# A change to a kernel

A Trainium2 kernel in raw Bass. Each change is traced through the code before it is run; then its result is given, and at the end why.

## The inputs

From the reference program:

~~~python
D_MODEL = 1024
BATCH = 1
SEQ = 256
DEPTH = 2
CONV_CH = 512
N_HEADS = 8
HEAD_DIM = 64
ATTN_CH = N_HEADS * HEAD_DIM
D_MIX = CONV_CH + ATTN_CH
D_IN = 2 * CONV_CH + 3 * ATTN_CH
CONV_K = 31
GRID_W = 64
WIN_R = 8
WIN_C = 16
Q_CB = 16
N_CB = GRID_W // Q_CB
BAND_C = Q_CB + WIN_C
D_FF = 2816
N_EXPERTS = 8
TOP_K = 2
D_FF_EXPERT = 3584
MOE_BLK = 128
N_DENSE = (DEPTH + 1) // 2
N_MOE = DEPTH // 2
D_PLE = 256
LN_EPS = 1e-5
DEEPNORM_ALPHA = (2.0 * DEPTH) ** 0.25
DEEPNORM_BETA = (8.0 * DEPTH) ** -0.25
CTX_LEN = 256
ATT_HEADS = 8
ATT_KV_HEADS = 2
ATT_HEAD_DIM = 64
ATT_WIDTH = ATT_HEADS * ATT_HEAD_DIM
KV_WIDTH = ATT_KV_HEADS * ATT_HEAD_DIM
WINDOW = 128
BLOCK = 128
ROPE_BASE = 10000.0
M_HEADS = 4
M_HEAD_DIM = 128
M_WIDTH = M_HEADS * M_HEAD_DIM
CONV_K_2 = 5
CHUNK = 128
N_DIR = 2
MIX_WIDTH = ATT_WIDTH + M_WIDTH
EPS = 1e-6
IN_COLS = 2 * ATT_WIDTH + 2 * KV_WIDTH + 5 * M_WIDTH + 2 * N_DIR * M_HEADS
_drawn_inputs = setup_inputs
def setup_inputs(seed=0):
    out = dict(first_inputs(seed))
    for name, value in second_inputs(seed + 1).items():
        if name != "x":
            out[name + "_2"] = value
    return out
def setup_inputs(seed=0):
    import zlib
    import numpy as np
    out = dict(_drawn_inputs(seed))
    spreads = {}
    factors = {'b_in': 4.811,
     'conv_b': 4.771,
     'conv_ln_g': 8.0,
     'conv_ln_b': 8.0,
     'rpb': 8.0,
     'ple_gate_b': 8.0,
     'b_ada_2': 5.401,
     'norm_g_2': 8.0,
     'conv_b_2': 176.654,
     'sink_2': 8.0,
     'head_g_2': 8.0,
     'final_g_2': 23.657}
    for name, (base, spread) in spreads.items():
        noise = np.random.default_rng([zlib.crc32(name.encode()), seed]).standard_normal(out[name].shape)
        drawn = base * np.exp(spread * noise) if base else spread * noise
        out[name] = __import__('jax').numpy.asarray(drawn.astype(out[name].dtype))
    for name, factor in factors.items():
        out[name] = (out[name] * factor).astype(out[name].dtype)
    return out
~~~

## The kernel

This version passes the check below. Parts that the changes do not touch are left out, as marked.

~~~python
from contextlib import ExitStack
import numpy as np
import concourse.bass as bass
from concourse import mybir
F32 = mybir.dt.float32
ALU = mybir.AluOpType
ACT = mybir.ActivationFunctionType
AX = mybir.AxisListType
P = 128
T = 256
TT = T // P
D = 1024
KC = D // P
DEPTH = 2
# ... lines 15 to 23 left out
D_FF = 2816
EXPERTS = 8
# ... lines 26 to 28 left out
ALPHA = (2.0 * DEPTH) ** 0.25
# ... lines 30 to 37 left out
GW = UC // KC
SLOTS = 6
MOE_SLOTS = 12
GROUPS_DENSE = D_FF // GW
GROUPS_EXPERT = D_FFE // GW
UNITS_IN = 10
UNITS_ADA = 3 * D // GW
UNITS_OUT = D // GW
# ... lines 46 to 59 stand in the diff
OUTS = [n for n in NORMS if not n.startswith("conv")]
def moe_order():
    for n in range(STEPS + 1):
        c, i = divmod(n, 3)
        if n < STEPS:
            for k in range(2):
                for r in (1 + n // GROUPS_EXPERT, 5 + n // GROUPS_EXPERT):
                    yield r, 3 * (n % GROUPS_EXPERT) + k
        if i == 0:
            if c:
                yield 4, 3 * (c - 1) + 2
            if c < CELLS:
                yield 0, 3 * c
                yield 0, 3 * c + 1
        elif i == 1:
            yield 4, 3 * c
            yield 4, 3 * c + 1
            yield 0, 3 * c + 2
# ... lines 78 to 83 stand in the diff
        if n < MOE_START:
            slot = n % SLOTS
        elif n < MOE_END:
            slot = (n - MOE_START) % MOE_SLOTS
        else:
            slot = (n - MOE_END) % SLOTS
        count, last = had.get(slot, (0, -1))
# ... lines 91 to 105 left out
def param_columns():
    c = Columns()
    c.add("ln_in_g", KC), c.add("ln_in_b", KC)
    for l in range(DEPTH):
        for name, n in (("b_a", CC), ("b_g", CC), ("b_q", CC), ("b_k", CC), ("conv_w", CC * CONV_K),
                        ("conv_b", CC), ("conv_ln_g", CC), ("conv_ln_b", CC), ("b_out", KC), ("ln1_g", KC),
                        ("ln1_b", KC), ("ple_gate_b", KC), ("ln2_g", KC), ("ln2_b", KC), ("b_v", CONV_CH),
# ... lines 113 to 127 left out
PC, CN = param_columns(), const_columns()
def build(nc, weights, params, consts, x_t, ctx_t, p_t, rel, out):
    with ExitStack() as ctx:
# ... lines 131 to 133 left out
        par = sb("par", [P, PC.n])
        con = sb("con", [P, CN.n])
        xc = sb("xc", [P, KC, 2 * T])
        small = sb("small", [P, 400])
        crowded = ctx.enter_context(nc.sbuf_tensor("crowded", [P, EXPERTS + 1], mybir.dt.int32))
# ... lines 139 to 141 left out
        def carver(space, limit):
            at = [0]
            def carve(*shape):
                n = int(np.prod(shape))
                v = space[:, at[0]:at[0] + n]
                at[0] += n
                assert at[0] <= limit, at[0]
                names = "abcd"[:len(shape)]
                if len(shape) > 1:
                    v = v.rearrange(f"p ({' '.join(names)}) -> p {' '.join(names)}",
                                    **{k: s for k, s in zip(names[1:], shape[1:])})
                return v
            return carve
        cut = carver(small, 400)
# ... lines 156 to 165 left out
        cut = carver(work, WORK)
        cen, sq = cut(KC, T), cut(KC, T)
        res, mix1, ple = cut(KC, T), cut(KC, T), cut(KC, T)
        h_tok = cut(TT, D)
# ... lines 170 to 173 left out
        p_sb = cut(DEPTH, 2, T)
        act_sb, silu_sb = cut(2, 2, T), cut(2, 2, T)
        cond_row = cut(2, T)
        std1, rstd1, sig_sb = cut(T), cut(T), cut(2, T)
# ... lines 178 to 181 left out
        def slot_view(slot):
            return ring[:, slot, :] if slot < SLOTS else extra[slot - SLOTS]
# ... lines 184 to 197 stand in the diff
        slot_of, gate, counts = by_expert[:, 0:2], by_expert[:, 2:4], by_expert[:, 5]
        cut = carver(work, WORK)
# ... lines 200 to 222 left out
        cut = carver(work[:, pre_at:pre_at + 8 * 2 * SEG2], 8 * 2 * SEG2)
        amask, decay = cut(8, P), cut(8, P)
        num, first_inter_s = cut(M_HEADS, M_DH + 1), cut(M_HEADS, M_DH + 1)
        cut = carver(work[:, aq_at:aq_at + 2560], 2560)
# ... lines 227 to 229 left out
        inter_s = (first_inter_s, last_inter_s)
        names = """weights_used inputs_loaded late_loaded rel_loaded rel_ready out_stored
# ... lines 232 to 238 stand in the diff
            first_silu first_weighted first_act first_added little_copied little_silu little_act little_added
            late_gates late_row late_row_out late_h late_silu late_weighted late_act late_down late_added
# ... lines 241 to 250 left out
        bank_full = [ctx.enter_context(nc.semaphore(f"bank_full{i}")) for i in range(8)]
# ... lines 252 to 257 left out
        def normk(name):
            return NORMS.index(name) + 1
        def chunks_of(name):
            return CC if name.startswith("conv") else KC
        def before(name):
            return sum(chunks_of(n) for n in NORMS[:NORMS.index(name)])
        def outk(name, chunk=KC - 1):
            return OUTS.index(name) * KC + chunk + 1
        def source(name, c):
            if name.startswith("ln1"):
                return s["mix_added"], KC * int(name[-1]) + c + 1
# ... lines 269 to 300 left out
        def _(eng):
# ... lines 302 to 304 left out
            release, held = [0], [0]
            def fill(key, bank, read_by):
                if readers[bank] is not None:
                    eng.wait_ge(*readers[bank])
                count[bank] += 1
                placed[key] = (bank, count[bank])
                readers[bank] = read_by
                return ps[:, bank, :]
# ... lines 313 to 320 left out
            def mm(o, lhs, rhs, start, stop, **kw):
                ins = eng.matmul(o, lhs, rhs, start=start, stop=stop, **kw)
                if release[0]:
                    ins.then_inc(s["weights_used"], int(release[0]))
                    release[0] = 0
                return ins
            def norm(name, src, chunks, n, centred=True, bank=0):
                k, base = normk(name), before(name)
# ... lines 329 to 337 left out
                for c in range(chunks):
                    eng.wait_ge(s["norm_squared"], base + c + 1)
                    last = mm(o[:, 0:n], ones, b[:, c, 0:n], c == 0, c == chunks - 1)
                last.then_inc(bank_full[bank + 1], 1)
            fresh = [None]
            def chunk_ready(c):
                if fresh[0] is not None:
                    eng.wait_ge(s["norm_out"], outk(fresh[0], c))
                    if fresh[0].startswith("rms"):
                        eng.wait_ge(s["norm_out_a"], KC * int(fresh[0][-1]) + c + 1)
                    if c == KC - 1:
                        fresh[0] = None
            def features(w, col, o, src, n, kc=KC, wide=GW):
                for c in range(kc):
                    if kc == KC:
                        chunk_ready(c)
                    last = mm(o, w[:, c * wide + col:c * wide + col + P], src[:, c, 0:n], c == 0, c == kc - 1)
                return last
# ... lines 356 to 360 left out
            def block1_projection(l):
                fresh[0] = "in" if l == 0 else "ln2_0"
                for j in range(CC):
# ... lines 364 to 366 left out
                    features(w, P, o[:, T:2 * T], xc, T).then_inc(bank_full[j % 4], 1)
                for j in range(CC):
# ... lines 369 to 371 left out
                    features(w, P, o[:, T:2 * T], xc, T).then_inc(bank_full[4 + j % 4], 1)
                for j in range(2):
# ... lines 374 to 376 left out
                    tokens(w, GW, o[:, T:2 * T], xc, 1).then_inc(bank_full[4 + j], 1)
# ... lines 378 to 430 left out
            def block1_out(l):
                eng.wait_ge(s["conv_mixed"], CC * (l + 1))
                eng.wait_ge(s["nbr_out"], CC * (l + 1))
                for c in range(KC):
# ... lines 435 to 437 left out
                    o = fill(("mix", l, c), b, (s["mix_biased"], KC * l + c + 1))
                    features(w, (c % 2) * P, o[:, 0:T], mix1, T).then_inc(bank_full[b], 1)
            def ple_products(l):
                eng.wait_ge(s["late_loaded"], 16 * N_LATE)
                w = next_unit()
                for c in range(KC):
                    if c % 2 == 0:
                        o = fill(("ple", l, c // 2), 2 + c // 2, (s["ple_copied"], 4 * l + c // 2 + 1))
# ... lines 446 to 453 stand in the diff
                    b = 4 + c % 4
                    o = fill(("pgate", l, c), b, (s["ple_gate"], KC * l + c + 1))
                    features(w, (c % 2) * P, o[:, 0:T], xc, T).then_inc(bank_full[b], 1)
            def router():
                o = fill(("logits",), 0, (s["logits_out"], 1))
                for t in range(TT):
                    for c in range(KC):
                        last = mm(o[:, t * 8:t * 8 + 8], xc[:, c, t * P:t * P + P],
                                  par[:, PC("w_router", c * EXPERTS, EXPERTS)], c == 0, c == KC - 1)
                last.then_inc(bank_full[0], 1)
            def places():
                eng.wait_ge(s["chosen_out"], 1)
                o = fill(("places",), 0, (s["places_out"], 1))
# ... lines 467 to 471 left out
            def turn_tokens():
                for t in range(TT):
                    for half in range(2):
                        b = 2 * t + half
                        o = fill(("htok", t, half), b, (s["h_turned"], b + 1))
                        for c in range(4):
                            last = eng.transpose(o[:, c * P:c * P + P], xc[:, 4 * half + c, t * P:t * P + P], ident)
                        last.then_inc(bank_full[b], 1)
            def moe():
                G = GROUPS_EXPERT
                order = moe_order()
                def take(rank, unit, beside=False):
                    assert next(order) == (rank, unit)
                    return next_unit(beside)
# ... lines 486 to 549 left out
                def first_down(c):
                    eng.wait_ge(s["first_act"], c + 1)
                    w = take(0, 3 * c + 2)
                    for part in range(4):
                        b = 5 + part % 2
                        o = fill(("first_y", c, part), b, (s["first_added"], 4 * c + part + 1))
                        for f in range(2):
                            for k in range(2):
                                at = k * D + (2 * part + f) * P
                                last = mm(o[:, f * T:f * T + T], w[:, at:at + P], act_sb[:, c % 2, k, :], k == 0, k == 1)
                        last.then_inc(bank_full[b], 1)
                def little_up(c):
                    o = fill(("little_h", c), 7, (s["little_copied"], c + 1))
                    for k in range(2):
                        w = take(4, 3 * c + k)
                        for f in range(KC):
                            q = f % 4
                            last = mm(o[COL * q:COL * q + COL, k * GW:(k + 1) * GW], xg[:, f, PAIRS * P:SEL],
# ... lines 568 to 576 left out
                def little_down(c):
                    eng.wait_ge(s["little_act"], c + 1)
                    w = take(4, 3 * c + 2)
                    o = fill(("little_y", c), 7, (s["little_added"], c + 1))
                    for q in range(4):
                        half, k = divmod(q, 2)
# ... lines 583 to 588 stand in the diff
                    final = pair == PAIRS - 1
                    for part in range(4):
                        b = (5, 6, 2, 3)[part] if final else 5 + part % 2
                        o = fill(("scatter", pair, part), b, (s["scattered"], 4 * pair + part + 1))
                        for f in range(2):
                            c = 2 * part + f
                            last = mm(o[:, f * T:f * T + T], y_sb[:, c * P:c * P + P], sel_t[:, pair, :], True, not final)
                            if final:
                                own = slice(64 * (c // 4), 64 * (c // 4) + 64)
                                last = mm(o[:, f * T:f * T + T], little_y[own, (c % 4) * P:(c % 4) * P + P],
                                          sel_t[own, PAIRS, :], False, True)
                        last.then_inc(bank_full[b], 1)
                gather()
                for n in range(STEPS + 1):
# ... lines 603 to 615 left out
                    else:
                        little_fold(c)
                        if c in (5, 9):
# ... lines 619 to 624 stand in the diff
                is_over = eng.value_load(crowded[0:1, EXPERTS:EXPERTS + 1], min_val=0, max_val=1)
                with eng.If(is_over != 0):
                    for r in readers:
                        eng.wait_ge(*r)
                    with eng.Fori(0, EXPERTS - 1) as it:
# ... lines 630 to 632 left out
                        for g in range(G):
                            for k in range(2):
                                eng.wait_ge(late_in[k], 16 * G * it + 16 * (g + 1))
                                for half in range(2):
                                    for c in range(KC):
                                        at = c * GW + half * P
                                        last = eng.matmul(ps[:, 4 + half, k * T:k * T + T], extra[k][:, at:at + P],
                                                          xc[:, c, 0:T], start=c == 0, stop=c == KC - 1)
# ... lines 641 to 645 left out
                            for k in range(2):
                                for f in range(KC):
                                    at = k * D + f * P
# ... lines 649 to 654 left out
            def ffn():
# ... lines 656 to 662 left out
                for g in range(GROUPS_DENSE + 1):
                    if g < GROUPS_DENSE:
# ... lines 665 to 671 left out
                        for c in range(2):
                            features(w, c * P, ps[:, b + c, T:2 * T], xc, T).then_inc(bank_full[b + c], 1)
# ... lines 674 to 688 left out
            def block2_first(l):
                n_q = 2 * T if l == 0 else T
                fresh[0] = f"rms{l}"
                for c in range(CC + 1):
# ... lines 693 to 696 left out
                    features(w, (c % 2) * P, o[:, 0:n], xn, n).then_inc(bank_full[c % 4], 1)
# ... lines 698 to 707 left out
                for c in range(CC):
# ... lines 709 to 711 left out
                    features(w, (c % 2) * P, o[:, 0:n_q], xn, n_q).then_inc(bank_full[c], 1)
# ... lines 713 to 928 left out
            def block2_out_start(l):
                eng.wait_ge(s["att_out"], CC * (l + 1))
                started = []
                for c in range(4):
                    if c % 2 == 0:
                        w = next_unit()
                        if c == 2:
                            release[0] = False
# ... lines 937 to 940 left out
            def block2_out(l, started):
                eng.wait_ge(s["mh_mixed"], 4 if l == 0 else 6)
                for c, (w, o) in enumerate(started):
                    if c == 2:
                        release[0] = True
# ... lines 946 to 953 left out
            norm("in", xc, KC, T)
            for l in range(DEPTH):
# ... lines 956 to 960 left out
                block1_attention(l, filler)
                for _ in filler:
# ... lines 963 to 977 stand in the diff
                norm(f"rms{l}", xc, KC, 2 * T, centred=False)
                block2_first(l)
# ... lines 980 to 984 left out
            norm("final", xc, KC, T, centred=False)
            assert unit_no[0] == UNITS, (unit_no[0], UNITS)
        def tile(eng, *key):
            b, n = placed[key]
            eng.wait_ge(bank_full[b], n)
            return ps[:, b, :]
        @block.sync
        def _(eng):
            eng.dma_start(con[:, 0:CN.early], consts[:, 0:CN.early]).then_inc(s["inputs_loaded"], 16)
            eng.dma_start(xc[:, :, 0:T], x_t).then_inc(s["inputs_loaded"], 16)
            eng.dma_start(par[:, :], params).then_inc(s["inputs_loaded"], 16)
            def load(n, unit):
                slot, _, before = RING[n]
                if before >= 0:
                    eng.wait_ge(s["weights_used"], before + 1)
                eng.dma_start(slot_view(slot), weights[unit]).then_inc(weights_in[slot], 16)
            for n in range(MOE_START):
                load(n, n)
            eng.wait_ge(s["order_out"], 1)
# ... lines 1004 to 1010 stand in the diff
            eng.dma_start(out, cen).then_inc(s["out_stored"], 16)
            eng.wait_ge(s["out_stored"], 16)
# ... lines 1013 to 1027 left out
        def _(eng):
            def norm(name, chunks, n, centred=True, src=None):
                k, base = normk(name), before(name)
                for c in range(chunks):
                    if centred:
                        eng.wait_ge(s["norm_centered"], base + c + 1)
# ... lines 1034 to 1040 left out
                eng.activation(o[:, 0:n], v[:, 0:n], ACT.Sqrt, bias=con[:, CN(eps)], scale=1.0 / (chunks * P))\
# ... lines 1042 to 1066 left out
            def conv_silu(l):
                for j in range(CC):
                    eng.wait_ge(s["norm_scaled"], before(f"conv{l}") + j + 1)
                    eng.activation(mix1[:, j, :], cen[:, j, :], ACT.Silu, bias=par[:, PC(f"conv_ln_b{l}", j)],
                                   scale=par[:, PC(f"conv_ln_g{l}", j)]).then_inc(s["conv_mixed"], 1)
            def block1_attention(l, filler):
                for i in range(HEADS + 4):
# ... lines 1074 to 1078 left out
                    if i < HEADS:
                        k = HEADS * l + i + 1
                        eng.wait_ge(s["nbr_max"], k)
                        for t in range(TT):
                            eng.activation(prob1[:, i % 3, t, :], prob1[:, i % 3, t, :], ACT.Exp,
                                           bias=rmax[:, i % 3, t:t + 1], accum_out=rsum[:, i % 3, t:t + 1])\
# ... lines 1085 to 1089 left out
            def block1_out(l):
                for c in range(KC):
                    o = tile(eng, "mix", l, c)
                    eng.activation(sq[:, c, :], o[:, 0:T], ACT.Identity, bias=par[:, PC(f"b_out{l}", c)])\
                        .then_inc(s["mix_biased"], 1)
            def ple_products(l):
                for c in range(4):
# ... lines 1097 to 1108 stand in the diff
            def tokens_copy():
                for t in range(TT):
                    for half in range(2):
                        o = tile(eng, "htok", t, half)
                        eng.activation(h_tok[:, t, half * 512:half * 512 + 512], o, ACT.Copy).then_inc(s["h_turned"], 1)
            def moe():
                G = GROUPS_EXPERT
# ... lines 1116 to 1122 stand in the diff
                        .then_inc(s["selt_out"], 1)
                o = tile(eng, "grow")
                eng.activation(gate_row, o[:, 0:T], ACT.Copy).then_inc(s["grow_out"], 1)
                for n in range(STEPS + 1):
# ... lines 1127 to 1142 left out
                        eng.activation(little_s.rearrange("p a b -> p (a b)"), o[:, 0:2 * COL], ACT.Silu)\
                            .then_inc(s["little_silu"], 1)
# ... lines 1145 to 1150 stand in the diff
                        base = eng.value_load(crowded[0:1, bass.ds(it + 1, 1)], min_val=0,
                                              max_val=(EXPERTS - 1) * MOE_UNITS)
                        eng.wait_ge(s["late_row"], it + 1)
                        eng.activation(gate_row, ps[:, 6, 0:T], ACT.Copy).then_inc(s["late_row_out"], 1)
                        for g in range(G):
                            eng.wait_ge(s["late_down"], G * it + (g + 1))
                            for k in range(3):
                                eng.dma_start(extra[k], weights[base + (MOE_START + 3 * g + k)]).then_inc(late_in[k], 16)
                            eng.wait_ge(s["late_h"], G * it + (g + 1))
                            eng.activation(silu_sb[:, 0], ps[:, 4:6, 0:T], ACT.Silu).then_inc(s["late_silu"], 1)
            def ffn():
                for g in range(GROUPS_DENSE):
# ... lines 1163 to 1166 left out
            def block2_first(l):
# ... lines 1168 to 1181 left out
                eng.activation(labs, labs, ACT.Ln, bias=con[:, CN("one")]).then_inc(s["lf_ln"], 1)
# ... lines 1183 to 1215 left out
            def block2_attention(l):
                items = att_pairs(l)
                for n in range(att_rounds(l)):
# ... lines 1219 to 1227 left out
                    if n < len(items):
# ... lines 1229 to 1232 left out
                        for half in range(2):
                            bias = rmax[:, k % 4, half:half + 1]
# ... lines 1235 to 1302 left out
            def mlstm_beside_projections(l):
# ... lines 1304 to 1314 left out
                eng.activation(mos[:, 0:q_tiles, :], mos[:, 0:q_tiles, :], ACT.Sigmoid).then_inc(s["mos_out"], 1)
# ... lines 1316 to 1318 left out
            def mlstm_std(l):
# ... lines 1320 to 1322 left out
                eng.activation(rms_i[:, 0:n], rms_s[:, 0:n], ACT.Sqrt, bias=con[:, CN("eps6")], scale=1.0 / M_DH)\
# ... lines 1324 to 1326 left out
            eng.dma_start(p_sb, p_t).then_inc(s["late_loaded"], 16)
            eng.dma_start(xc[:, :, T:2 * T], ctx_t).then_inc(s["late_loaded"], 16)
            eng.wait_ge(s["prep_done"], 1)
            eng.activation(cond_s[:, :, 0:2], par[:, PC.all("cond")].rearrange("p (c e) -> p c e", e=2), ACT.Silu)\
                .then_inc(s["cond_ready"], 1)
            norm("in", KC, T)
            for l in range(DEPTH):
# ... lines 1334 to 1339 left out
                block1_attention(l, filler)
                for _ in filler:
# ... lines 1342 to 1354 stand in the diff
                norm(f"rms{l}", KC, 2 * T, centred=False, src=xc)
                modulate(l)
# ... lines 1357 to 1360 left out
            norm("final", KC, T, centred=False, src=xc)
        @block.vector
        def _(eng):
# ... lines 1364 to 1371 left out
            def norm(name, src, chunks, n, gain, centred=True, dst=None):
                k, base = normk(name), before(name)
# ... lines 1374 to 1385 left out
                for c in range(chunks + 1):
# ... lines 1387 to 1389 left out
                    if c >= 1 and gain is not None:
                        eng.wait_ge(s["norm_scaled"], base + c)
# ... lines 1392 to 1426 left out
            def values(l):
                for j in range(2):
                    o = tile(eng, "v", l, j)
                    bias = rows(par[:, PC(f"b_v{l}", j * GW, GW)], TT)
                    eng.tensor_tensor(v1[:, :, j * GW:(j + 1) * GW], o.rearrange("p (a b) -> p a b", b=GW), bias,
                                      ALU.add).then_inc(s["v_out"], 1)
            def conditions(l):
                o = tile(eng, "mod", l)
                m = mod[:, l]
                bias = par[:, PC.all(f"b_ada{l}")].unsqueeze(2).broadcast_to([P, 3 * KC, 2])
# ... lines 1437 to 1459 left out
            def block1_out(l):
                for c in range(KC):
                    eng.wait_ge(s["mix_biased"], KC * l + c + 1)
                    eng.scalar_tensor_tensor(out=res[:, c, :], in0=xc[:, c, 0:T], scalar=ALPHA,
                                             in1=sq[:, c, :], op0=ALU.mult, op1=ALU.add).then_inc(s["mix_added"], 1)
                eng.wait_ge(s["mix_added"], KC * (l + 1))
            def routing():
                o = tile(eng, "logits")
                eng.tensor_copy(logits, o[:, 0:TT * 8].rearrange("p (a b) -> p a b", b=8))\
                    .then_inc(s["logits_out"], 1)
                eng.wait_ge(s["logits_out"], 1)
                link(eng.tensor_reduce(gmax[:, :, 0], logits, AX.X, ALU.max))
                eng.tensor_tensor(gexp, logits, gmax[:, :, 0:1].broadcast_to([P, TT, 8]), ALU.subtract)\
                    .then_inc(s["gate_exp"], 1)
# ... lines 1474 to 1484 left out
                eng.tensor_scalar(rank_t, rank_t, float(TOP_K), None, ALU.is_lt).then_inc(s["chosen_out"], 1)
                eng.wait_ge(s["chosen_out"], 1)
                eng.wait_ge(s["gate_exp"], 2)
# ... lines 1488 to 1491 left out
            def places():
# ... lines 1493 to 1496 left out
                eng.tensor_copy(counts, o[:, 16:24]).then_inc(s["places_out"], 1)
                eng.wait_ge(s["dve_order"], order[0])
                eng.wait_ge(s["places_out"], 1)
                link(eng.tensor_scalar(slot_of, slot_of, -1.0, None, ALU.add))
            def by_tokens():
# ... lines 1502 to 1515 left out
                eng.tensor_copy(crowded[:, 0:EXPERTS], by_rank[:, 4]).then_inc(s["order_out"], 1)
            def choose():
                iota = con[:, CN.all("slot")]
                for t in range(TT):
# ... lines 1520 to 1523 left out
                    eng.tensor_tensor(pairs[:, :, BIG:P], rows(iota[:, 0:LITTLE], PAIRS),
                                      own[:, 5:8].broadcast_to([P, PAIRS, LITTLE]), ALU.is_equal)
                    ins = eng.tensor_tensor(sel[:, t, PAIRS * P:SEL], iota[:, 0:LITTLE],
# ... lines 1527 to 1529 left out
                for t in range(TT):
                    pairs, pairs_g = (v[:, t, 0:PAIRS * P].rearrange("p (a b) -> p a b", b=P) for v in (sel, sel_g))
                    own = by_rank[:, 2 + t].unsqueeze(2)
                    eng.tensor_tensor(pairs_g[:, :, 0:BIG], pairs[:, :, 0:BIG],
                                      own[:, 1:4].broadcast_to([P, PAIRS, BIG]), ALU.mult)
                    eng.tensor_tensor(pairs_g[:, :, BIG:P], pairs[:, :, BIG:P],
                                      own[:, 5:8].broadcast_to([P, PAIRS, LITTLE]), ALU.mult)
                    eng.tensor_tensor(sel_g[:, t, PAIRS * P:].rearrange("p (a b) -> p a b", b=LITTLE),
                                      rows(sel[:, t, PAIRS * P:SEL], 4),
                                      by_rank[:, 2 + t, 4:5].unsqueeze(2).broadcast_to([P, 4, LITTLE]), ALU.mult)
                gates = by_rank[:, 2:4, 0:1]
                eng.tensor_tensor(gate_diag, rows(ident, TT), gates.broadcast_to([P, TT, P]), ALU.mult)\
                    .then_inc(s["moe_sel_g"], 1)
            def leftovers():
# ... lines 1544 to 1546 left out
                eng.tensor_scalar(crowded[:, EXPERTS:EXPERTS + 1], over_any, 0.5, None, ALU.is_gt)\
                    .then_inc(s["crowded_out"], 1)
                link(eng.tensor_tensor(late_gate, by_rank[:, 0:2], rows(capacity, TT), ALU.is_ge))
                link(eng.tensor_tensor(late_gate, late_gate, by_rank[:, 2:4], ALU.mult))
            def moe():
                G = GROUPS_EXPERT
                def add(o, b):
                    r = res[:, 2 * b:2 * b + 2, :]
                    return eng.tensor_tensor(r, o.rearrange("p (a b) -> p a b", b=T), r, ALU.add)
# ... lines 1556 to 1564 stand in the diff
                    if n < STEPS:
                        o = tile(eng, "pair_h", n)
                        eng.wait_ge(s["pair_silu"], n + 1)
                        eng.tensor_tensor(pair_a[:, n % 2, :], pair_s[:, n % 2, :], o[:, GW:2 * GW], ALU.mult)\
                            .then_inc(s["pair_act"], 1)
                    if i == 0:
# ... lines 1571 to 1578 left out
                        if c < CELLS:
                            v = silu_sb[:, c % 2]
                            eng.wait_ge(s["first_silu"], c + 1)
                            eng.tensor_tensor(v, v, rows(gate_row, 2), ALU.mult).then_inc(s["first_weighted"], 1)
                            o = tile(eng, "first_h", c, 1)
                            eng.wait_ge(s["first_weighted"], c + 1)
# ... lines 1585 to 1590 stand in the diff
                            o = tile(eng, "first_y", c, part)
                            if c:
                                eng.wait_ge(s["first_added"], 4 * (c - 1) + part + 1)
                            add(o, part).then_inc(s["first_added"], 1)
                    else:
# ... lines 1596 to 1600 left out
                        if c in (5, 9):
                            eng.wait_ge(s["first_added"], 4 * (c + 1))
                            scatter(c // 4 - 1)
# ... lines 1604 to 1609 stand in the diff
                is_over = eng.value_load(crowded[0:1, EXPERTS:EXPERTS + 1], min_val=0, max_val=1)
                with eng.If(is_over != 0):
                    eng.sem_inc(s["late_down"], 1)
                    eng.sem_inc(s["late_added"], 4)
                    with eng.Fori(0, EXPERTS - 1) as it:
                        eng.tensor_tensor(gate_diag, rows(ident, TT),
                                          late_gate[:, :, bass.ds(it + 1, 1)].broadcast_to([P, TT, P]), ALU.mult)\
# ... lines 1617 to 1629 left out
            def ple_products(l):
                eng.wait_ge(s["ple_copied"], 4 * (l + 1))
                for c in range(KC):
                    eng.wait_ge(s["ple_gate"], KC * l + c + 1)
                    eng.tensor_tensor(ple[:, c, :], ple[:, c, :], sig_sb[:, c % 2, :], ALU.mult)\
                        .then_inc(s["ple_out"], 1)
                eng.wait_ge(s["ple_out"], KC * (l + 1))
                ins = eng.scalar_tensor_tensor(out=res, in0=xc[:, :, 0:T], scalar=ALPHA, in1=ple,
                                               op0=ALU.mult, op1=ALU.add)
                ins.then_inc(s["res_ready"], 1)
                eng.wait_ge(s["res_ready"], l + 1)
# ... lines 1641 to 1669 left out
            def gates2(l):
                for t in range(4):
# ... lines 1672 to 1675 left out
                    eng.tensor_tensor(gf[:, t, :], o[:, P + 8:P + 16], par[:, gb[1]], ALU.add).then_inc(s["vg_out"], 1)
# ... lines 1677 to 1898 left out
            def block2_out(l):
                for c in range(KC):
                    o = tile(eng, "xo", l, c)
                    for e in range(2 if l == 0 else 1):
                        v = xc[:, c, e * T:(e + 1) * T]
# ... lines 1904 to 1909 left out
            for l in range(DEPTH):
                eng.tensor_scalar(bq_s[:, l, :], par[:, PC.all(f"b_q{l}")], DH ** -0.5, None, ALU.mult)
                eng.tensor_scalar(nsink[:, l, :], par[:, PC.all(f"sink{l}")], -1.0, None, ALU.mult)
# ... lines 1913 to 1916 left out
            norm("in", xc, KC, T, layer_gain("ln_in_g", "ln_in_b", xc))
            for l in range(DEPTH):
# ... lines 1919 to 1925 left out
                norm(f"ln1_{l}", res, KC, T, layer_gain(f"ln1_g{l}", f"ln1_b{l}", xc))
                if l == 1:
                    routing()
                    places()
# ... lines 1930 to 1939 stand in the diff
            prepare_block2()
            for l in range(DEPTH):
                coefficients(l)
                zero_margins()
                norm(f"rms{l}", xc, KC, 2 * T, modulate(l), centred=False)
# ... lines 1945 to 1951 left out
            norm("final", xc, KC, T,
                 lambda c, a: eng.tensor_scalar(cen[:, c, :], cen[:, c, :], par[:, PC("final_g", c)], None, ALU.mult),
                 centred=False, dst=cen)
def weight_units(a):
# ... lines 1956 to 1963 left out
    def whole(w):
        for c in range(0, w.shape[1], GW):
            columns(w, [(c, c + GW)])
# ... lines 1967 to 1974 left out
    for l in range(DEPTH):
# ... lines 1976 to 1981 left out
        for j in range(2):
            columns(w, [(q0 + 1024 + j * GW, q0 + 1024 + (j + 1) * GW)])
# ... lines 1984 to 1991 stand in the diff
                for g in range(0, D_FFE, GW):
# ... lines 1993 to 1998 stand in the diff
    def pairs(base, i):
        return [(base + i * DH, base + i * DH + DH), (base + (i + 4) * DH, base + (i + 4) * DH + DH)]
    for l in range(DEPTH):
# ... lines 2002 to 2016 left out
        whole(np.concatenate(rows, axis=0))
    assert n[0] == UNITS
    return units
def param_tile(a):
    t = np.zeros((P, PC.n), np.float32)
    def col(name, v):
        t[:, PC.all(name)] = v.reshape(-1, P).T
    def row(name, v):
        t[:, PC.all(name)] = v.reshape(1, -1)
# ... lines 2026 to 2111 left out
~~~

## The check

Each version is built for the chip and then run in the instruction-level simulator with its race detector on. The run must end, and the outputs must be finite and agree with the reference within bounds. A version can fail by a data race, a semaphore race, a deadlock, NaN or inf, wrong values, a read of memory that it has not written, or a refusal by the build. The simulator fills memory that was never written with NaN and refuses most reads of bytes that still belong to an earlier tile.

## Change 1, to the kernel above

~~~diff
--- before.py
+++ after.py
@@ -46,14 +46,16 @@
 UNITS_IN2 = ["aq", "aq", "ak", "vg", "az", "az", "mk", "mk", "mq", "mq", "mv", "mv", "mz", "mz", "mo", "mo"]
 CHUNKS2 = [4, 5, 6, 7, 0, 1, 2, 3]
 UNITS_BEFORE_FFN = UNITS_IN + UNITS_ADA + UNITS_OUT + 1 + UNITS_OUT
-MOE_START = 2 * UNITS_BEFORE_FFN + 3 * GROUPS_DENSE
+MOE_START = 2 * UNITS_BEFORE_FFN - UNITS_OUT + 3 * GROUPS_DENSE
 MOE_UNITS = 3 * GROUPS_EXPERT
 BIG, LITTLE, COL = 96, 32, 32
 PAIRS = 3
 SEL = PAIRS * (BIG + LITTLE) + LITTLE
 STEPS = PAIRS * GROUPS_EXPERT
 CELLS = GROUPS_EXPERT
-MOE_END = MOE_START + EXPERTS * MOE_UNITS
+MOE_END = MOE_START + EXPERTS * MOE_UNITS + UNITS_OUT
+GATE_CELLS = [3, 5, 7, 9]
+GATES = -1
 UNITS = MOE_END + DEPTH * (len(UNITS_IN2) + UNITS_OUT)
 assert STEPS == 3 * CELLS
 NORMS = ["in", "conv0", "ln1_0", "ln2_0", "conv1", "ln1_1", "ln2_1", "rms0", "rms1", "final"]
@@ -78,6 +80,8 @@
         if n:
             for r in (1 + (n - 1) // GROUPS_EXPERT, 5 + (n - 1) // GROUPS_EXPERT):
                 yield r, 3 * ((n - 1) % GROUPS_EXPERT) + 2
+        if i == 0 and c in GATE_CELLS:
+            yield GATES, GATE_CELLS.index(c)
 def ring_places():
     places, had = [], {}
     for n in range(UNITS):
@@ -184,14 +188,14 @@
         cut = carver(relb.rearrange("p a b c -> p (a b c)"), TT * HEADS * T)
         xg, little_y = cut(KC, SEL), cut(512)
         little_s, little_at = cut(2, COL), cut(2, COL)
-        cut = carver(ple.rearrange("p a b -> p (a b)"), KC * T)
-        sel_t, y_sb = cut(PAIRS + 1, T), cut(D)
+        y_sb = p_sb.rearrange("p a b c -> p (a b c)")
         cut = carver(h_tok.rearrange("p a b -> p (a b)"), TT * D)
         pair_s, pair_a, pair_at, little_part = cut(2, GW), cut(2, GW), cut(2, GW), cut(512)
         cut = carver(work[:, GLU + 2 * UC:PROB - TT * HEADS * T], 1144)
         sel, gate_row = cut(TT, SEL), cut(T)
         cut = carver(work[:, TAIL:], WORK - TAIL)
         sel_g, gate_diag = cut(TT, (PAIRS + 1) * P), cut(TT, P)
+        sel_t = sel_g.rearrange("p a b -> p (a b)").rearrange("p (a b) -> p a b", b=T)
         by_expert, by_rank, spread = cut(6, EXPERTS), cut(6, EXPERTS), cut(6, EXPERTS, EXPERTS)
         place_of, one_hot, over, late_gate = cut(EXPERTS), cut(EXPERTS, EXPERTS), cut(EXPERTS), cut(TT, EXPERTS)
         over_any = cut(1)
@@ -232,7 +236,7 @@
             norm_src norm_centered norm_squared norm_std norm_scaled norm_out norm_out_a coef_out
             cond_ready cond_row prep_done glu_gate glu_out qk_out v_out mod_out conv_mixed
             nbr_scored nbr_max nbr_exp nbr_prob nbr_turned nbr_out
-            mix_biased mix_added ple_copied ple_gate ple_out logits_out gate_exp chosen_out places_out
+            mix_biased mix_added ple_copied ple_gate ple_out ple_added logits_out gate_exp chosen_out places_out
             crowded_out h_turned ffn_silu ffn_act res_added
             order_out res_ready moe_sel moe_sel_g xg_a xg_d selt_out grow_out
             pair_silu pair_act pair_at_out pair_y_a pair_y_d scattered
@@ -446,8 +450,10 @@
                     last = features(w, c * P, o[:, (c % 2) * T:(c % 2) * T + T], p_sb[:, l], T, kc=2, wide=D)
                     if c % 2:
                         last.then_inc(bank_full[2 + c // 2], 1)
-                if l == 0:
-                    fresh[0] = "ln1_0"
+                if l == 1:
+                    release[0], held[0] = held[0], 0
+            def ple_gates(l):
+                fresh[0] = "ln1_0"
                 for c in range(KC):
                     if c % 2 == 0:
                         w = next_unit()
@@ -583,6 +589,12 @@
                         at = k * D + half * 512
                         last = mm(o[COL * q:COL * q + COL, :], little_at[:, k, :], w[:, at:at + 512], True, True)
                     last.then_inc(bank_full[7], 1)
+                def gates(j):
+                    w = take(GATES, j)
+                    o = fill(("late_gate", j), 7, (s["ple_gate"], KC + 2 * j + 2))
+                    for f in range(2):
+                        last = features(w, f * P, o[:, f * T:f * T + T], xc, T)
+                    last.then_inc(bank_full[7], 1)
                 def scatter(pair):
                     eng.wait_ge(s["pair_y_a"], pair + 1)
                     eng.wait_ge(s["pair_y_d"], pair + 1)
@@ -619,6 +631,8 @@
                             scatter(c // 4 - 1)
                     if n:
                         pair_down(n - 1)
+                    if i == 0 and c in GATE_CELLS:
+                        gates(GATE_CELLS.index(c))
                 eng.wait_ge(s["little_added"], CELLS)
                 scatter(PAIRS - 1)
                 assert next(order, None) is None
@@ -963,15 +977,15 @@
                     pass
                 block1_out(l)
                 norm(f"ln1_{l}", res, KC, T)
+                ple_products(l)
                 if l == 1:
                     eng.wait_ge(s["norm_out"], outk(f"ln1_{l}"))
                     router()
                     turn_tokens()
                     places()
-                ple_products(l)
-                if l == 1:
                     moe()
                 else:
+                    ple_gates(l)
                     ffn()
                 norm(f"ln2_{l}", res, KC, T)
             for l in range(DEPTH):
@@ -1004,7 +1018,10 @@
             base = [eng.value_load(crowded[0:1, r:r + 1], min_val=0, max_val=(EXPERTS - 1) * MOE_UNITS)
                     for r in range(EXPERTS)]
             for m, (rank, unit) in enumerate(moe_order()):
-                load(MOE_START + m, base[rank] + (MOE_START + unit))
+                if rank == GATES:
+                    load(MOE_START + m, MOE_END - UNITS_OUT + unit)
+                else:
+                    load(MOE_START + m, base[rank] + (MOE_START + unit))
             for n in range(MOE_END, UNITS):
                 load(n, n)
             eng.wait_ge(s["norm_out"], outk("final"))
@@ -1097,12 +1114,14 @@
                     o = tile(eng, "ple", l, c)
                     eng.activation(ple[:, 2 * c:2 * c + 2, :].rearrange("p a b -> p (a b)"), o, ACT.Copy)\
                         .then_inc(s["ple_copied"], 1)
+            def ple_gate(l, c, o):
+                if KC * l + c >= 2:
+                    eng.wait_ge(s["ple_out"], KC * l + c - 1)
+                eng.activation(sig_sb[:, c % 2, :], o, ACT.Sigmoid, bias=par[:, PC(f"ple_gate_b{l}", c)])\
+                    .then_inc(s["ple_gate"], 1)
+            def ple_gates(l):
                 for c in range(KC):
-                    o = tile(eng, "pgate", l, c)
-                    if KC * l + c >= 2:
-                        eng.wait_ge(s["ple_out"], KC * l + c - 1)
-                    eng.activation(sig_sb[:, c % 2, :], o[:, 0:T], ACT.Sigmoid,
-                                   bias=par[:, PC(f"ple_gate_b{l}", c)]).then_inc(s["ple_gate"], 1)
+                    ple_gate(l, c, tile(eng, "pgate", l, c)[:, 0:T])
             def gate_exp():
                 eng.wait_ge(s["gate_exp"], 1)
                 eng.activation(gexp, gexp, ACT.Exp).then_inc(s["gate_exp"], 1)
@@ -1116,7 +1135,7 @@
                 for c in range(0, KC, 2):
                     o = tile(eng, "xg", c)
                     eng.activation(xg[:, c, :], o[:, 0:SEL], ACT.Copy).then_inc(s["xg_a"], 1)
-                eng.wait_ge(s["res_ready"], 2)
+                tile(eng, "selt", 1)
                 for b in range(2):
                     o = tile(eng, "selt", b)
                     eng.activation(sel_t[:, 2 * b:2 * b + 2, :].rearrange("p a b -> p (a b)"), o, ACT.Copy)\
@@ -1145,6 +1164,11 @@
                     if n and n % G == 0:
                         o = tile(eng, "pair_y", n // G - 1, 0)
                         eng.activation(y_sb[:, 0:512], o, ACT.Copy).then_inc(s["pair_y_a"], 1)
+                    if i == 0 and c in GATE_CELLS:
+                        j = GATE_CELLS.index(c)
+                        o = tile(eng, "late_gate", j)
+                        for f in range(2):
+                            ple_gate(1, 2 * j + f, o[:, f * T:f * T + T])
                 is_over = eng.value_load(crowded[0:1, EXPERTS:EXPERTS + 1], min_val=0, max_val=1)
                 with eng.If(is_over != 0):
                     with eng.Fori(0, EXPERTS - 1) as it:
@@ -1342,13 +1366,13 @@
                     pass
                 block1_out(l)
                 norm(f"ln1_{l}", KC, T)
+                ple_products(l)
                 if l == 1:
                     gate_exp()
                     tokens_copy()
-                ple_products(l)
-                if l == 1:
                     moe()
                 else:
+                    ple_gates(l)
                     ffn()
                 norm(f"ln2_{l}", KC, T)
             for l in range(DEPTH):
@@ -1556,9 +1580,24 @@
                 def scatter(pair):
                     for part in range(4):
                         add(tile(eng, "scatter", pair, part), part).then_inc(s["scattered"], 1)
+                def gates(j):
+                    c = 2 * j
+                    eng.wait_ge(s["ple_copied"], 8)
+                    for f in range(2):
+                        eng.wait_ge(s["ple_gate"], KC + c + f + 1)
+                        eng.tensor_tensor(ple[:, c + f, :], ple[:, c + f, :], sig_sb[:, f, :], ALU.mult)\
+                            .then_inc(s["ple_out"], 1)
+                    eng.wait_ge(s["first_added"], 4 * GATE_CELLS[j])
+                    if GATE_CELLS[j] == 6:
+                        eng.wait_ge(s["scattered"], 4)
+                    eng.wait_ge(s["ple_out"], KC + c + 2)
+                    eng.tensor_tensor(res[:, c:c + 2, :], res[:, c:c + 2, :], ple[:, c:c + 2, :], ALU.add)\
+                        .then_inc(s["ple_added"], 1)
                 for c in range(1, KC, 2):
                     o = tile(eng, "xg", c)
                     eng.tensor_copy(xg[:, c, :], o[:, 0:SEL]).then_inc(s["xg_d"], 1)
+                eng.tensor_scalar(res, xc[:, :, 0:T], ALPHA, None, ALU.mult).then_inc(s["res_ready"], 1)
+                eng.wait_ge(s["res_ready"], 2)
                 eng.wait_ge(s["grow_out"], 1)
                 for n in range(STEPS + 1):
                     c, i = divmod(n, 3)
@@ -1585,6 +1624,8 @@
                             eng.tensor_tensor(act_sb[:, c % 2], v, o.rearrange("p (a b) -> p a b", b=T), ALU.mult)\
                                 .then_inc(s["first_act"], 1)
                     elif i == 1:
+                        if c in GATE_CELLS:
+                            eng.wait_ge(s["ple_added"], GATE_CELLS.index(c) + 1)
                         if c in (6, 10):
                             eng.wait_ge(s["scattered"], 4 * (c // 4))
                         for part in range(4):
@@ -1604,6 +1645,8 @@
                     if n and n % G == 0:
                         o = tile(eng, "pair_y", n // G - 1, 1)
                         eng.tensor_copy(y_sb[:, 512:1024], o).then_inc(s["pair_y_d"], 1)
+                    if i == 0 and c in GATE_CELLS:
+                        gates(GATE_CELLS.index(c))
                 eng.wait_ge(s["first_added"], 4 * CELLS)
                 scatter(PAIRS - 1)
                 eng.wait_ge(s["scattered"], 4 * PAIRS)
@@ -1930,10 +1973,9 @@
                     by_tokens()
                     choose()
                     leftovers()
-                ple_products(l)
-                if l == 1:
                     moe()
                 else:
+                    ple_products(l)
                     ffn()
                 norm(f"ln2_{l}", res, KC, T, layer_gain(f"ln2_g{l}", f"ln2_b{l}", xc))
             eng.wait_ge(s["norm_out"], outk("ln2_1"))
@@ -1984,8 +2026,8 @@
         whole(a["w_ada_2"][l])
         whole(a["w_out"][l])
         put(a["ple_w"][l], None)
-        whole(a["ple_gate_w"][l])
         if l == 0:
+            whole(a["ple_gate_w"][l])
             ffn(a["ffn_w1"][0], a["ffn_w3"][0], a["ffn_w2"][0])
         else:
             for e in range(EXPERTS):
@@ -1993,6 +2035,7 @@
                     columns(a["moe_w1"][0, e], [(g, g + GW)])
                     columns(a["moe_w3"][0, e], [(g, g + GW)])
                     put(a["moe_w2"][0, e][g:g + GW], None)
+            whole(a["ple_gate_w"][l])
     A = 512
     at = dict(aq=0, ak=A, av=A + 128, az=A + 256, mq=2 * A + 256, mk=3 * A + 256, mv=4 * A + 256, mo=5 * A + 256,
               mz=6 * A + 256, mi=7 * A + 256, mf=7 * A + 264)
~~~

### Trace

1. Inventory, in diff order.
- Constants: `MOE_START` drops 4 units, `MOE_END` gains the term `UNITS_OUT` and so keeps its value; `GATE_CELLS`, `GATES` are new.
- `moe_order`: four new entries `(-1, j)`.
- Views: `y_sb` moves from `ple` to `p_sb`; `sel_t` moves from `ple` onto `sel_g`.
- Semaphore `ple_added` is new.
- PE: `ple_products` split, `ple_gates` for l=0, `gates(j)` on bank 7 in `moe`; `ple_products` moved ahead of the router; `release`/`held` set for l=1.
- Sync: loads for rank -1 use a fixed index.
- ACT: `ple_gate` helper; `res_ready` wait replaced by `tile("selt", 1)`; late gates; call order.
- DVE: `gates(j)`, `res` scaled copy, waits on `ple_added`; `ple_products` only for l=0.
- Host: the gate matrix of l=1 is put after the experts.

2. Units. GW=256, so `UNITS_BEFORE_FFN` = 10+12+4+1+4 = 31. `MOE_START` = 62-4+33 = 91. Experts give 8·42 = 336, `MOE_END` = 431, and the gate units lie at 427..430. Host order for l=1: `ple_w` is unit 90, experts 91..426, gate 427..430. Sync loads `MOE_END - UNITS_OUT + unit`, which is 427+j. The total is unchanged, so the asserts on UNITS hold. The fallback index `base + (MOE_START + 3*g + k)` still starts at the expert block.

3. Order. The new yield comes for n = 9, 15, 21, 27, after the `pair_down` entries of that n. PE calls `pair_down(n - 1)` and then `gates(...)`. `take(GATES, j)` matches. At n=42, c=14 is not in the list.

4. Ring. 91 % 6 = 1, so slot 0 was last used by unit 90, the `ple_w` unit. The first MoE load (slot 0) therefore waits `weights_used` >= 91, and unit 90 would normally be released only by the next unit's matmul. Does it deadlock? The added `release[0], held[0] = held[0], 0` makes the router's first `mm` carry the pending count. `next_unit` itself is left out. The printed pieces (`held` starts at 0, `int(release[0])`, release set False for one unit and later True for one) fit a `held` that counts units taken and not yet released, which is 1 here. The router runs before `order_out`, so sync gets its count. TensorE matmuls complete in program order, so the release follows unit 90's last read.

5. `y_sb` on `p_sb`: 2·2·256 = 1024 = D. The last reads of `p_sb[:, 1]` are PE's `ple_products(1)`. The writers ACT and DVE first call `tile("pair_y", ...)`, whose increment comes from later matmuls. Ordered.

6. `sel_t` on `sel_g`: 2·512 = 4·256 = 1024 columns. The selt tiles come out of `sel_g`, and ACT overwrites `sel_g`. `tile(eng, "selt", 1)` waits for the second tile before the first copy, and the first was issued earlier on PE if fills go 0, 1. Could selt 1 need selt 0's bank read first? That would hang; the fill lines are left out. Two tiles of 512 columns each need a whole bank, and nothing printed puts them in one. Lifetime: `late_gate` and `gate_diag` sit in the same carve and live into the fallback, so that region stays owned throughout the MoE. No printed DVE line reads `sel_g` after `moe_sel_g`.

7. PE early part. For l=1 the ple tiles fill banks 2..5. `turn_tokens` fills 0..3, waiting on `ple_copied` for 2 and 3. ACT runs `ple_products` before `gate_exp` and `tokens_copy`, so these copies do not wait on DVE routing. Both queues agree. `ple` is no longer overlaid by `sel_t`, so its data survives until the gates.

8. `fresh`: `ple_gates` runs only for l=0 and sets "ln1_0". In the MoE `fresh[0]` is None, since earlier passes over eight chunks clear it. PE itself waited for `norm_out` of ln1_1 before the router, so `xc` is ready.

9. Bank 7. At n=9, little_down(2) fills it with reader (`little_added`, 3); gates(0) then waits for that. Does DVE do this add before its own gates? The printed i==1 branch has no little work. A later place, i==2, would already have blocked `little_up` at i==1, which precedes the `pair_h` that DVE's i==2 needs. So it is in i==0, ahead of DVE's gates. `little_up(3)` next waits `ple_gate` >= 10, which ACT gives at the end of n=9. Two groups of 256 columns run one after the other; the second start clears bits, not data. One increment follows both.

10. ACT chain: j=0 waits `ple_out` >= 7, then 8, both met by l=0. j=1 waits 9, 10, supplied by DVE gates(0). j=3, f=1 waits 14, supplied by gates(2). DVE gates(j) waits `ple_gate` 9+2j and 10+2j. `sig_sb[:, f]` agrees with c % 2. No cycle: the gates stand where the pair_y copies stand at n=14 and 28, after `pair_down`.

11. `res` on DVE. The scaled copy reads `xc`; DVE had passed `tile("logits")`, issued by PE after the full `norm_out`. `res_ready` reaches 2 and is waited before any add. gates(0) at cell 3 waits `first_added` >= 12, exactly cells 0..2. i==1 then waits `ple_added` >= 1. Cells 5, 7, 9 give 20, 28, 36 and 2, 3, 4.

12. Scatter and gates: `GATE_CELLS[j] == 6` is never true. Is a wait on scatter 0 missing? Scatter 0 runs at cell 5, i==2; cell 6, i==1 waits `scattered` >= 4 and then adds. gates(2) at cell 7 waits `first_added` >= 28, which follows those adds. Scatter 1 at cell 9, i==2 follows `ple_added` >= 4 and `first_added` >= 40. Closed.

13. Arithmetic: `res` = ALPHA·xc + experts + ple·sigmoid, with chunks 2j and 2j+1 each added once. The bias column is `ple_gate_b1` at 2j+f. The DVE waits for `ple_copied` >= 8 and for `ple_out` >= 10+2j before the sum. Values agree with the old formula except for order of addition.

14. Weighing. No fault follows from the printed lines. The riskiest new access is ACT writing `sel_t` over `sel_g`, closed by `tile(eng, "selt", 1)`; next is the slot 0 load, closed by the explicit release. What remains is hidden: the selt banks, `next_unit`, and the semaphore count. The forecast is a pass, with a hang as the likeliest alternative.

Verdict before the run: it passes the check (chance of passing: 82 in 100).

### Result

The version passed the check. It also gave the right result on a Trainium2 chip.

## Why change 1 passed

A near version deadlocked:

~~~text
DeadlockException: Deadlock detected!
simulate(): machine quiescent with 17 timeline(s) still parked — deadlock:
  core 0 I-13756: parked on SemWait { wait: SyncWait { sync_type: semaphore, id: 233, ant_name: Some("bank_full2"), wait_mode: sem_ge_imm, wait_value: Some(23), wait_reg: None }, receive_overhead_ns: 8 }
  core 0 I-16235: parked on SemWait { wait: SyncWait { sync_type: semaphore, id: 233, ant_name: Some("bank_full2"), wait_mode: sem_ge_imm, wait_value: Some(23), wait_reg: None }, receive_overhead_ns: 11 }
[cut]
~~~

From that version to this one:

~~~diff
--- before.py
+++ after.py
@@ -451,4 +451,6 @@
                     if c % 2:
                         last.then_inc(bank_full[2 + c // 2], 1)
+                if l == 1:
+                    release[0], held[0] = held[0], 0
             def ple_gates(l):
                 fresh[0] = "ln1_0"
~~~

The weak place is the handover of ring slot 0 into the MoE. `MOE_START` is now 91, and 91 % 6 = 1, so slot 0 last held unit 90, the l=1 `ple_w` unit. The first MoE load also goes to slot 0 and waits for `weights_used` >= 91.

PE adds a finished unit's count through a later `mm`, when `release[0]` is set. Four gate units used to follow `ple_w`, so unit 90 was released long before the MoE. They now come later in the order, and the next unit after 90 is the MoE's first. Taking it needs the load, and the load needs unit 90's release: a cycle.

`release[0], held[0] = held[0], 0` after `ple_products(1)` breaks it. The router's first `mm` takes no unit and carries the count. TensorE matmuls complete in program order, so the release follows the last read of unit 90.

The near version lacks only those two lines. Its machine goes quiescent with 17 timelines parked, two of them on `bank_full2` >= 23. These are likely readers of a later PE product in bank 2; the cut message names neither the sync nor the PE wait. The deciding rule comes from the code: a slot's refill must not wait for a count that only a matmul on the refilled data would carry.

The trace in hindsight. The forecast was right. Step 4 decided it: it found slot 0, unit 90 and the wait for 91, and closed the cycle with the explicit release. The near run bears this out. 

Step 4's `held` of 1, step 6's selt banks and step 9's place for the `little_added` work rested on left-out lines. The pass settles, for the simulator, the doubts about hangs there. Step 14 put the `sel_t` overlay ahead of the slot 0 load; the near run shows the load was a real edge, while no run without `tile(eng, "selt", 1)` is shown.

To carry over. When a change moves or removes weight units between two phases of a ring whose release rides on a later matmul, find which unit last held the next phase's first slot, and check that its release is issued before the engine waits for that slot's refill.
